# mLSTM phase: every chunk of q/k and k/v kept in SBUF and loaded once for both scan directions, with the loops unrolled

A Trainium2 kernel in raw Bass, reviewed for correctness before it was run.

## The reference

~~~python
import jax
import jax.numpy as jnp
from jax import lax
import numpy as np
D_MODEL = 1024
BATCH = 1
SEQ = 256
DEPTH = 2
DEC_BATCH = 1
DEC_SEQ = 2048
PAST_LEN = 128
GRID_W = 64
HEAD_DIM = 64
NORM_EPS = 1e-6
MLSTM_HEADS = 4
MLSTM_W = MLSTM_HEADS * HEAD_DIM
MLSTM_CHUNK = 128
CONV_K = 3
FGATE_BIAS = 3.0
GQA_Q_HEADS = 6
GQA_KV_HEADS = 2
GQA_W = GQA_Q_HEADS * HEAD_DIM
GQA_KV_W = GQA_KV_HEADS * HEAD_DIM
AXIS_DIM = HEAD_DIM // 2
ROPE_THETA = 10000.0
Q_BLOCK = 128
DIL_PATTERNS = ((128, 1), (512, 4), (2048, 16))
DIL_HEADS_PER_GROUP = 2
DIL_HEADS = DIL_HEADS_PER_GROUP * len(DIL_PATTERNS)
DIL_W = DIL_HEADS * HEAD_DIM
MIX_W = MLSTM_W + GQA_W + DIL_W
IN_SPLITS = (MLSTM_W, MLSTM_W, MLSTM_W, MLSTM_W, 4 * MLSTM_HEADS, MLSTM_W,
             GQA_W, GQA_KV_W, GQA_KV_W, GQA_W,
             DIL_W, DIL_W, DIL_W, DIL_W)
IN_COLS = sum(IN_SPLITS)
kernel_name = 'hybrid_mlstm_gqa_dilated_encoder'
F32 = jnp.float32
def rms_norm(x, g):
    xf = x.astype(F32)
    y = xf * lax.rsqrt(jnp.mean(xf * xf, axis=-1, keepdims=True) + NORM_EPS)
    return (y * g.astype(F32)).astype(x.dtype)
def head_rms(a, g):
    return a * lax.rsqrt(jnp.mean(a * a, axis=-1, keepdims=True) + NORM_EPS) * g.astype(F32)
def to_heads(a, n):
    B, T, _ = a.shape
    return a.reshape(B, T, n, -1).transpose(0, 2, 1, 3)
def from_heads(a):
    B, H, T, D = a.shape
    return a.transpose(0, 2, 1, 3).reshape(B, T, H * D)
def centred_dwconv(x, w, b):
    K = w.shape[0]
    p = K // 2
    T = x.shape[1]
    xp = jnp.pad(x, ((0, 0), (p, p), (0, 0)))
    out = xp[:, 0:T] * w[0].astype(F32)
    for j in range(1, K):
        out = out + xp[:, j:j + T] * w[j].astype(F32)
    return out + b.astype(F32)
def axial_rope(T):
    rows = T // GRID_W
    r, c = jnp.meshgrid(jnp.arange(rows), jnp.arange(GRID_W), indexing='ij')
    r = r.reshape(-1).astype(F32)
    c = c.reshape(-1).astype(F32)
    inv = ROPE_THETA ** (-jnp.arange(0, AXIS_DIM, 2, dtype=F32) / AXIS_DIM)
    ang = jnp.concatenate([r[:, None] * inv, c[:, None] * inv], axis=-1)
    return jnp.cos(ang), jnp.sin(ang)
def apply_rope(x, cos, sin):
    half = HEAD_DIM // 2
    x1, x2 = x[..., :half], x[..., half:]
    return jnp.concatenate([x1 * cos - x2 * sin, x1 * sin + x2 * cos], axis=-1)
def alibi_slopes():
    return jnp.exp2(-8.0 * jnp.arange(1, DIL_HEADS + 1, dtype=F32) / DIL_HEADS)
def mlstm_scan(q, k, v, i_pre, f_pre):
    B, H, T, Dh = q.shape
    L = MLSTM_CHUNK
    nc = T // L
    log_f = jax.nn.log_sigmoid(f_pre)
    def chunks(a):
        return jnp.moveaxis(a.reshape(B, H, nc, L, *a.shape[3:]), 2, 0)
    causal = jnp.tril(jnp.ones((L, L), dtype=bool))
    def step(carry, xs):
        C, n, m = carry
        qc, kc, vc, ic, fc = xs
        bcum = jnp.cumsum(fc, axis=-1)
        b_tot = bcum[..., -1]
        d_intra = jnp.where(causal, bcum[..., :, None] - bcum[..., None, :] + ic[..., None, :], -jnp.inf)
        d_inter = bcum + m[..., None]
        m_row = jnp.maximum(d_inter, jnp.max(d_intra, axis=-1))
        w_intra = jnp.exp(d_intra - m_row[..., None]) * jnp.einsum('bhld,bhsd->bhls', qc, kc)
        w_inter = jnp.exp(d_inter - m_row)
        num = (w_inter[..., None] * jnp.einsum('bhld,bhde->bhle', qc, C)
               + jnp.einsum('bhls,bhse->bhle', w_intra, vc))
        den = w_inter * jnp.einsum('bhld,bhd->bhl', qc, n) + jnp.sum(w_intra, axis=-1)
        h = num / jnp.maximum(jnp.abs(den), jnp.exp(-m_row))[..., None]
        g = b_tot[..., None] - bcum + ic
        m_new = jnp.maximum(b_tot + m, jnp.max(g, axis=-1))
        decay = jnp.exp(b_tot + m - m_new)
        kw = jnp.exp(g - m_new[..., None])[..., None] * kc
        C_new = decay[..., None, None] * C + jnp.einsum('bhsd,bhse->bhde', kw, vc)
        n_new = decay[..., None] * n + jnp.sum(kw, axis=2)
        return (C_new, n_new, m_new), h
    init = (jnp.zeros((B, H, Dh, Dh), F32), jnp.zeros((B, H, Dh), F32), jnp.zeros((B, H), F32))
    xs = (chunks(q), chunks(k), chunks(v), chunks(i_pre), chunks(log_f))
    _, hs = lax.scan(step, init, xs)
    return jnp.moveaxis(hs, 0, 2).reshape(B, H, T, Dh)
def mlstm_mixer(q, k, v, o, gates, z, conv_w, conv_b, out_gain):
    qk = jax.nn.silu(centred_dwconv(jnp.concatenate([q, k], axis=-1), conv_w, conv_b))
    q, k = jnp.split(qk, 2, axis=-1)
    qh = to_heads(q, MLSTM_HEADS)
    kh = to_heads(k, MLSTM_HEADS) * HEAD_DIM ** -0.5
    vh = to_heads(v, MLSTM_HEADS)
    i_f, f_f, i_b, f_b = jnp.split(jnp.swapaxes(gates, 1, 2), 4, axis=1)
    h_fwd = mlstm_scan(qh, kh, vh, i_f, f_f)
    rev = lambda t: jnp.flip(t, axis=2)
    h_bwd = rev(mlstm_scan(rev(qh), rev(kh), rev(vh), rev(i_b), rev(f_b)))
    h = jax.nn.sigmoid(to_heads(o, MLSTM_HEADS)) * (h_fwd + h_bwd)
    hn = h * lax.rsqrt(jnp.mean(h * h, axis=-1, keepdims=True) + NORM_EPS)
    return from_heads(hn) * out_gain.astype(F32) * jax.nn.silu(z)
def gqa_mixer(q, k, v, z, q_norm, k_norm, cos, sin):
    B, T, _ = q.shape
    G = GQA_Q_HEADS // GQA_KV_HEADS
    qh = apply_rope(head_rms(to_heads(q, GQA_Q_HEADS), q_norm), cos, sin) * HEAD_DIM ** -0.5
    kh = apply_rope(head_rms(to_heads(k, GQA_KV_HEADS), k_norm), cos, sin)
    vh = to_heads(v, GQA_KV_HEADS)
    nb = T // Q_BLOCK
    qb = jnp.moveaxis(qh.reshape(B, GQA_KV_HEADS, G, nb, Q_BLOCK, HEAD_DIM), 3, 0)
    def attend(qblk):
        s = jnp.einsum('bkgqd,bksd->bkgqs', qblk, kh)
        p = jax.nn.softmax(s, axis=-1)
        return jnp.einsum('bkgqs,bksd->bkgqd', p, vh)
    ob = lax.map(attend, qb)
    o = jnp.moveaxis(ob, 0, 3).reshape(B, GQA_Q_HEADS, T, HEAD_DIM)
    return from_heads(o) * jax.nn.silu(z)
def dilated_branch(q, k, v, slopes, dilation, n_side):
    B, H, T, Dh = q.shape
    S = T // dilation
    nblk = -(-S // n_side)
    pad = nblk * n_side - S
    def gather_blocks(a):
        a = jnp.swapaxes(a.reshape(B, H, S, dilation, Dh), 2, 3)
        a = jnp.pad(a, ((0, 0), (0, 0), (0, 0), (0, pad), (0, 0)))
        return a.reshape(B, H, dilation, nblk, n_side, Dh)
    qb, kb, vb = gather_blocks(q), gather_blocks(k), gather_blocks(v)
    def band(a):
        ap = jnp.pad(a, ((0, 0), (0, 0), (0, 0), (1, 1), (0, 0), (0, 0)))
        return jnp.concatenate([ap[:, :, :, :-2], ap[:, :, :, 1:-1], ap[:, :, :, 2:]], axis=4)
    kw, vw = band(kb), band(vb)
    qi = jnp.arange(n_side)[:, None]
    kj = jnp.arange(3 * n_side)[None, :]
    rel = kj - n_side - qi
    key_pos = jnp.arange(nblk)[:, None, None] * n_side + (kj - n_side)[None]
    valid = (jnp.abs(rel) <= n_side)[None] & (key_pos >= 0) & (key_pos < S)
    bias = -slopes[:, None, None, None, None] * (jnp.abs(rel) * dilation).astype(F32)
    s = jnp.einsum('bhrnqd,bhrnkd->bhrnqk', qb, kw) * HEAD_DIM ** -0.5 + bias
    s = jnp.where(valid, s, -jnp.inf)
    lse = jax.nn.logsumexp(s, axis=-1)
    o = jnp.einsum('bhrnqk,bhrnkd->bhrnqd', jnp.exp(s - lse[..., None]), vw)
    def scatter_back(a, rest):
        a = a.reshape(B, H, dilation, nblk * n_side, *rest)[:, :, :, :S]
        return jnp.swapaxes(a, 2, 3).reshape(B, H, T, *rest)
    return scatter_back(o, (Dh,)), scatter_back(lse, ())
def dilated_mixer(q, k, v, z, slopes):
    qh, kh, vh = to_heads(q, DIL_HEADS), to_heads(k, DIL_HEADS), to_heads(v, DIL_HEADS)
    outs, lses = [], []
    for g, (window, dilation) in enumerate(DIL_PATTERNS):
        sl = slice(g * DIL_HEADS_PER_GROUP, (g + 1) * DIL_HEADS_PER_GROUP)
        o_g, l_g = dilated_branch(qh[:, sl], kh[:, sl], vh[:, sl], slopes[sl], dilation, window // (2 * dilation))
        outs.append(o_g)
        lses.append(l_g)
    alpha = jax.nn.softmax(jnp.stack(lses, axis=0), axis=0)
    o = jnp.concatenate([outs[g] * alpha[g][..., None] for g in range(len(DIL_PATTERNS))], axis=1)
    return from_heads(o) * jax.nn.silu(z)
def mixer_layer(h, w_in, gate_bias, conv_w, conv_b, out_gain, q_norm, k_norm, w_out, cos, sin, slopes):
    proj = jnp.matmul(h, w_in).astype(F32)
    cuts = [int(c) for c in np.cumsum(IN_SPLITS)[:-1]]
    (mq, mk, mv, mo, mg, mz, gq, gk, gv, gz, dq, dk, dv, dz) = jnp.split(proj, cuts, axis=-1)
    a = mlstm_mixer(mq, mk, mv, mo, mg + gate_bias.astype(F32), mz, conv_w, conv_b, out_gain)
    b = gqa_mixer(gq, gk, gv, gz, q_norm, k_norm, cos, sin)
    c = dilated_mixer(dq, dk, dv, dz, slopes)
    mixed = jnp.concatenate([a, b, c], axis=-1).astype(w_out.dtype)
    return jnp.matmul(mixed, w_out)
def trunk(x, norm_pre, w_in, mlstm_gate_bias, mlstm_conv_w, mlstm_conv_b, mlstm_out_gain,
          gqa_q_norm, gqa_k_norm, w_out, norm_post):
    T = x.shape[1]
    cos, sin = axial_rope(T)
    slopes = alibi_slopes()
    for l in range(DEPTH):
        h = rms_norm(x, norm_pre[l])
        y = mixer_layer(h, w_in[l], mlstm_gate_bias[l], mlstm_conv_w[l], mlstm_conv_b[l], mlstm_out_gain[l],
                        gqa_q_norm[l], gqa_k_norm[l], w_out[l], cos, sin, slopes)
        x = x + rms_norm(y, norm_post[l]).astype(x.dtype)
    return x
def setup_inputs(seed: int = 0) -> dict:
    key = jax.random.key(seed)
    ks = jax.random.split(key, 12)
    nrm = lambda k, s: jax.random.normal(k, s, dtype=F32)
    gate_mask = jnp.asarray(np.repeat(np.array([0.0, 1.0, 0.0, 1.0], np.float32), MLSTM_HEADS))
    return {
        'x_prompt': nrm(ks[0], (BATCH, SEQ, D_MODEL)),
        'x_sample': nrm(ks[1], (DEC_BATCH, DEC_SEQ, D_MODEL)),
        'norm_pre': 1.0 + 0.02 * nrm(ks[2], (DEPTH, D_MODEL)),
        'w_in': nrm(ks[3], (DEPTH, D_MODEL, IN_COLS)) * D_MODEL ** -0.5,
        'mlstm_gate_bias': FGATE_BIAS * gate_mask + 0.1 * nrm(ks[4], (DEPTH, 4 * MLSTM_HEADS)),
        'mlstm_conv_w': nrm(ks[5], (DEPTH, CONV_K, 2 * MLSTM_W)) * CONV_K ** -0.5,
        'mlstm_conv_b': 0.02 * nrm(ks[6], (DEPTH, 2 * MLSTM_W)),
        'mlstm_out_gain': 1.0 + 0.02 * nrm(ks[7], (DEPTH, MLSTM_W)),
        'gqa_q_norm': 1.0 + 0.02 * nrm(ks[8], (DEPTH, HEAD_DIM)),
        'gqa_k_norm': 1.0 + 0.02 * nrm(ks[9], (DEPTH, HEAD_DIM)),
        'w_out': nrm(ks[10], (DEPTH, MIX_W, D_MODEL)) * MIX_W ** -0.5,
        'norm_post': 1.0 + 0.02 * nrm(ks[11], (DEPTH, D_MODEL)),
    }
def reference(x_prompt, x_sample, norm_pre, w_in, mlstm_gate_bias, mlstm_conv_w, mlstm_conv_b,
              mlstm_out_gain, gqa_q_norm, gqa_k_norm, w_out, norm_post):
    y_prompt = trunk(x_prompt, norm_pre, w_in, mlstm_gate_bias, mlstm_conv_w, mlstm_conv_b,
                     mlstm_out_gain, gqa_q_norm, gqa_k_norm, w_out, norm_post)
    y_sample = trunk(x_sample, norm_pre, w_in, mlstm_gate_bias, mlstm_conv_w, mlstm_conv_b,
                     mlstm_out_gain, gqa_q_norm, gqa_k_norm, w_out, norm_post)
    return (y_prompt, y_sample)
_drawn_inputs = setup_inputs
def setup_inputs(seed=0):
    import zlib
    import numpy as np
    out = dict(_drawn_inputs(seed))
    spreads = {}
    factors = {'gqa_q_norm': 8.0, 'gqa_k_norm': 8.0}
    for name, (base, spread) in spreads.items():
        noise = np.random.default_rng([zlib.crc32(name.encode()), seed]).standard_normal(out[name].shape)
        drawn = base * np.exp(spread * noise) if base else spread * noise
        out[name] = jnp.asarray(drawn.astype(out[name].dtype))
    for name, factor in factors.items():
        out[name] = (out[name] * factor).astype(out[name].dtype)
    return out
~~~

## The kernel before

This version passed the check below.

Parts that the change does not touch are left out, as marked.

~~~python
from contextlib import ExitStack
import numpy as np
import concourse.bass as bass
from concourse import mybir
F32 = mybir.dt.float32
F32R = mybir.dt.float32r
ALU = mybir.AluOpType
ACT = mybir.ActivationFunctionType
AX = mybir.AxisListType
P = 128
D_MODEL = 1024
KT = D_MODEL // P
SEQ, DEC_SEQ = 256, 2048
TOK = SEQ + DEC_SEQ
NT = TOK // P
NTP = SEQ // P
DEPTH = 2
HD = 64
EPS = 1e-6
DMA = 16
CT_MQ, CT_MK, CT_MV = 0, 2, 4
CT_Z, CT_MO = 6, 14
CT_GQ, CT_GK, CT_GV = 16, 19, 20
CT_GATES = 21
CT_DILATED = 22
NCT = 31
CHUNK = 384
NCH = TOK // CHUNK
GQ_HEADS, KV_HEADS = 6, 2
GQ_PER_KV = GQ_HEADS // KV_HEADS
QC = 512
NQC = DEC_SEQ // QC
DIL = ((128, 1), (512, 4), (2048, 16))
NG = len(DIL)
SIDE = 64
PADTOK = SIDE + TOK + SIDE
MH = 4
GR = MH * NT
BIG = 1.0e30
# ... lines 40 to 47 left out
CREDITS = {
# ... lines 49 to 53 left out
STORES = {"project": ((NCT + 1) // 2 + 2, NCT // 2 + 1), "prepare": (8, 8),
          "gqa": (GQ_HEADS * NQC // 2,) * 2, "finish": (NT // 2, NT // 2)}
CONSTS = {"prepare": 6, "mlstm": 1, "finish": 2}
# ... lines 57 to 63 left out
class Kernel:
# ... lines 65 to 68 left out
    def sem(self, name):
        if name not in self.sems:
            self.sems[name] = self.ctx.enter_context(self.nc.semaphore(name))
        return self.sems[name]
    def dram(self, name, shape):
        self.a[name] = self.nc.dram_tensor(name, list(shape), F32).ap()
        return self.a[name]
def sbuf(k, ctx, name, shape, dtype=F32):
    return ctx.enter_context(k.nc.sbuf_tensor(f"{name}{k.layer}", list(shape), dtype))
def psum(k, ctx, name, shape):
    return ctx.enter_context(k.nc.psum_tensor(f"{name}{k.layer}", list(shape), F32))
# ... lines 80 to 87 left out
def pre_norm(k, L, h_hi, h_lo, ident, cols):
    nc = k.nc
    NU = 3
    NB = NT // NU
# ... lines 92 to 154 left out
KW = P + 2 * SIDE
# ... lines 156 to 164 left out
ORDER = [CT_DILATED + NG * kind + g for g in range(NG) for kind in range(3)] + list(range(CT_DILATED))
DL_FIRST = 26
WHALVES = 2 * KT
WEIGHTS = NCT + WHALVES
def weights_value(L, i):
    return (L * len(range(i % 2, WEIGHTS, 2)) + i // 2 + 1) * DMA
def project(k, L, h_hi, h_lo, zeros, ident):
    nc = k.nc
    phases = k.sem("phases_stored")
    NBLK = NG * NT
    NL = 3
    NSLOT = NCT * NCH
    with ExitStack() as ctx:
# ... lines 178 to 276 left out
        def _(pe):
# ... lines 278 to 296 left out
            def turn_values(j):
                past(pe, vc_ok, NBLK, j)
                for t in range(2):
                    mm = pe.transpose(ps_v[:, t, :], kv[j % NL][:, 1, t * P:(t + 1) * P], ident)
                mm.then_inc(vt_ok, 1)
            def turn(j):
                u = j % 2
                past(pe, p_ok, NBLK, j + 1)
                past(pe, pt_ok, NBLK, j - 1)
                for h in range(2):
                    for t in range(2):
                        mm = pe.transpose(ps_t[u][:, h * 2 + t, :], sb_[u][:, h, t * P:(t + 1) * P], ident)
                mm.then_inc(turned, 1)
            def weigh(j):
                u = j % 2
# ... lines 312 to 314 left out
                for h in range(2):
                    for t in range(2):
                        mm = pe.matmul(ps_o[:, h * HD:(h + 1) * HD], pt[:, h * 2 + t, :],
                                       v_t[u][:, t, h * HD:(h + 1) * HD], start=(t == 0), stop=(t == 1))
                mm.then_inc(pv_ok, 1)
            for s in range(NSLOT):
                chunk(s)
# ... lines 322 to 327 left out
                if weighed is not None:
                    weigh(weighed)
        def evict(engine, copy, s, sem):
            pos, c = divmod(s, NCH)
            u, lo, hi = pos % 2, c * CHUNK, (c + 1) * CHUNK
            if pos >= 2:
                engine.wait_ge(stored[u], stored_before(pos))
            past(engine, done, NSLOT, s + 1)
            if not dilation(pos):
# ... lines 337 to 389 left out
        def _(dve):
# ... lines 391 to 396 left out
            def bias(j):
# ... lines 398 to 406 left out
                past(dve, lse_ok, NBLK, j - 1)
                nc.vector.tensor_reduce(nmax[u][:], sb_[u][:], AX.X, ALU.max, negate=True).then_inc(nmax_ok, 1)
            def denominators(j):
                u = j % 2
# ... lines 411 to 416 left out
            def output(j):
# ... lines 418 to 421 left out
                nc.vector.tensor_tensor(out[u][:, :, 0:HD], ps_o[:, 0:2 * HD].rearrange("p (h e) -> p h e", e=HD),
                                        bc_free(den[u][:, 2:4], HD), ALU.mult).then_inc(out_ok, 1)
            split(0)
            for s in range(NSLOT):
# ... lines 426 to 437 left out
PIECES = ((0, SEQ + 2 * QC), (SEQ + 2 * QC, TOK))
TM = 5
def prepare(k, L, gate_cols, decay, ident, cols):
    nc = k.nc
    phases = k.sem("phases_stored")
    W = PIECES[0][1]
    NJ = 4
    SMOOTH = (2, 3, 0, 1)
    TURNS = ((4, "load", CT_GV), (2, "load", CT_MV), (0, "smoothed", 0), (3, "load", CT_MV + 1), (1, "smoothed", 1))
    GROUPS = -(-NT // 4)
    TRA, TRD = (TM * GROUPS + 1) // 2, TM * GROUPS // 2
    with ExitStack() as ctx:
# ... lines 450 to 484 left out
        NA, NV = 14, 32
        NA1, NV1, NV2, NV3 = 6, 14, 20, 32
        NIN = 6
# ... lines 488 to 491 left out
        def groups(i):
            return [(i * GROUPS + g, g * 4, min(4, NT - g * 4)) for g in range(GROUPS)]
        def copy_turned(engine, copy, parity, i):
            if i is None:
                return
            if i >= 2:
                engine.wait_ge(t_stored[i % 2], (L * ((TM + 1 - i % 2) // 2) + i // 2) * DMA)
            for g, tile, n in groups(i):
                if g % 2 == parity:
                    if g == (i + 1) * GROUPS - 1:
                        engine.wait_ge((tr_dve, tr_act)[parity], L * (TRD, TRA)[parity] + (g - 1) // 2 + 1)
                    engine.wait_ge(turned, L * TM * GROUPS + g + 1)
                    copy(t_out[i % 2][:, tile:tile + n, :], tr[g % 2][:, 0:n, :]).then_inc((tr_act, tr_dve)[parity], 1)
        def ends_of(t, d):
# ... lines 506 to 509 left out
        def _(sp):
# ... lines 511 to 528 left out
            def store_smooth(j):
                sp.wait_ge(smooth_ok, L * NJ + j + 1)
                if j < 2:
                    sp.dma_start(k.a["mqk"][4 + j], y[j % 2][:]).then_inc(y_stored[j % 2], DMA)
                else:
                    for e_ in range(2):
                        rows = slice(e_ * HD, (e_ + 1) * HD)
                        sp.dma_start(k.a["mqk"][(j - 2) * 2 + e_, rows], y[j % 2][rows, :]).then_inc(y_stored[j % 2], DMA)
            def store_turn(i):
                if i is not None:
# ... lines 539 to 543 left out
            def ends_to_heads():
# ... lines 545 to 548 left out
                for d in range(2):
                    sp.dma_start(m_in[d][:], k.a["gate_ends"][d].rearrange("(h c) x -> h c x", h=MH)).then_inc(hop, DMA)
            def stabilisers_to_chunks():
                sp.wait_ge(sv, L * NV + NV2)
                for d in range(2):
                    sp.dma_start(k.a["gate_m"][d].rearrange("(h c) -> h c", h=MH), m_out[d][:]).then_inc(hop, DMA)
                sp.wait_ge(hop, (L * 8 + 6) * DMA)
                for d in range(2):
# ... lines 557 to 568 left out
            load_smooth(0)
            sp.dma_start(par[:], k.a["conv_par"][at(L)].rearrange("a p c j -> p (a c) j")).then_inc(const_in, DMA)
            sp.dma_start(gain[:], k.a["gain_qk"][at(L)].rearrange("a p c -> p (a c)")).then_inc(const_in, DMA)
            for dst, src in ((sm_scale, "cv_scale"), (blk, "head_ones"), (rot, "rope_swap"), (scale, "rq_scale")):
                sp.dma_start(dst[:], k.a[src]).then_inc(const_in, DMA)
            sp.dma_start(bias[:], k.a["gate_bias"][at(L)].rearrange("a p c -> p (a c)")).then_inc(g_in, DMA)
            sp.dma_start(carries[:], k.a["carries"]).then_inc(g_in, DMA)
            for d in range(2):
# ... lines 577 to 602 left out
        def _(act):
# ... lines 604 to 651 left out
            def gate_weights():
# ... lines 653 to 659 left out
                assert st.n == NA
            act.wait_ge(const_in, consts_value(L, "prepare"))
            for j in range(NJ):
                square(j, 0)
# ... lines 664 to 681 left out
        def _(dve):
# ... lines 683 to 776 left out
            def gate_carries():
# ... lines 778 to 782 left out
                assert st.n == NV3, st.n
            dve.wait_ge(const_in, consts_value(L, "prepare"))
            nc.vector.tensor_tensor(gain[:], gain[:], scale[:], ALU.mult).then_inc(gain_ok, 1)
            dve.wait_ge(gain_ok, L + 1)
# ... lines 787 to 806 left out
        @block.gpsimd
        def _(pool):
            pool.wait_ge(table_in, (L + 1) * 2 * DMA)
            for j in range(NJ):
                for u, (a, z) in enumerate(PIECES):
                    pool.wait_ge(qn_ok, item(j, u) + 1)
                    if j:
                        pool.wait_ge(lo_ok, item(j - 1, u) + 1)
                    nc.gpsimd.tensor_tensor(t1[u][:], qn[u][:], cos[:, a:z], ALU.mult).then_inc(t1_ok, 1)
        @block.tensor
        def _(pe):
# ... lines 818 to 834 left out
            def turn(i):
# ... lines 836 to 845 left out
                for g, tile, n in groups(i):
                    if g >= 2:
                        pe.wait_ge((tr_act, tr_dve)[g % 2], L * (TRA, TRD)[g % 2] + g // 2)
                    for t in range(n):
                        mm = pe.transpose(tr[g % 2][:, t, :], tile_src[:, (tile + t) * P:(tile + t + 1) * P], ident)
                    mm.then_inc(turned, 1)
            pe.wait_ge(const_in, consts_value(L, "prepare"))
            for j in range(NJ):
                sum_squares(j, 0)
# ... lines 855 to 862 left out
            for d in range(2):
                for i, t in enumerate((a_, wi, em, kws)):
                    mm = pe.transpose(tr[d][:, i, 0:GR], t[d][:], ident[0:GR, 0:GR])
                mm.then_inc(g_turned, 1)
def attend_gqa(k, L, ident, cols, zeros, w_hi, w_lo):
    nc = k.nc
    phases = k.sem("phases_stored")
    NKT = DEC_SEQ // P
    LEAD = 4
    with ExitStack() as ctx:
# ... lines 873 to 900 left out
        SAMPLE = GQ_HEADS * NQC
        ITEMS = [(i // NQC, i % NQC, False) for i in range(SAMPLE)]
        for p in reversed(range(GQ_HEADS)):
            ITEMS.insert(4 * p + 2, (p, NQC, True))
        NI = len(ITEMS)
        TILES = [(o, kt) for o, (_, _, prompt) in enumerate(ITEMS) for kt in range(NTP if prompt else NKT)]
        NTILE = len(TILES)
        FIRST = [TILES.index((o, 0)) for o in range(NI)] + [NTILE]
        MAXES = [(o, n) for o, (_, _, prompt) in enumerate(ITEMS) for n in range(NTP if prompt else NKT)]
        NMAX = len(MAXES)
        HEADSTART = NKT + LEAD
        NFILL, NFILLQ, NFILLV = 5 * KV_HEADS, NQC + 4, NQC + 4 + KV_HEADS
        RPIECE = HD
# ... lines 914 to 922 left out
        def key_tile(f):
            o, kt = TILES[f]
            return kt if ITEMS[o][2] else NTP + kt
        def past(engine, sem, total, n):
            if n > 0:
                engine.wait_ge(sem, L * total + n)
        def by_dve(f):
            return f % 4 == 3
        def low_ready(engine, f):
            if by_dve(f):
                past(engine, plo_dve, NTILE // 4, f // 4 + 1)
            elif f >= 0:
                past(engine, plo_pool, NTILE - NTILE // 4, f - f // 4 + 1)
        SPLIT_AT = [24 * i + 3 for i in range(WHALVES)]
# ... lines 937 to 944 left out
        def _(sp):
# ... lines 946 to 970 left out
            for g in range(2):
                v_cols = slice(4 * P + g * HD, 4 * P + (g + 1) * HD)
                sp.dma_start(v[g][:], k.a["tokmaj"][:, v_cols].rearrange("(n p) d -> p n d", p=P)).then_inc(v_in, DMA)
            for o in range(2, NQC + 1):
                load(o)
# ... lines 976 to 993 left out
        def _(pe):
            pe.wait_ge(kv_in, (L + 1) * 4 * DMA)
            def max_product(m):
# ... lines 997 to 1004 left out
                pe.matmul(ps_x[m % 2][:, 0:w], q_hi2[c][:, q * P:(q + 1) * P], k_both[h // GQ_PER_KV][:, key0:key0 + w],
                          start=True, stop=True).then_inc(max_done, 1)
            def max_rows(o):
                past(pe, nmax_ok, NI, o + 1)
                for q in range(width(o) // P):
                    mm = pe.matmul(ps_m[0:2, q * P:(q + 1) * P], nmax[o % 2][:, q, :], ident_r[:], start=True, stop=True)
                mm.then_inc(row_done, 1)
            def scores(f):
                o, kt = TILES[f]
                h, c, _ = ITEMS[o]
# ... lines 1015 to 1017 left out
                if kt == 0:
                    past(pe, row_ok, NI, o + 1)
                pe.matmul(ps_s[f % 2][:, 0:w], k_one[g][:, tile], q_lom[c][:, 0:w], start=False, stop=True).then_inc(scored, 1)
            def weigh(f):
                o, kt = TILES[f]
# ... lines 1023 to 1033 left out
            pe.wait_ge(kone_in, (L + 1) * 2 * DMA)
            pe.wait_ge(fill, (L + 1) * NFILL)
            pe.wait_ge(fill_v, (L + 1) * NFILLV)
            max_rows(0)
# ... lines 1038 to 1048 left out
        def _(act):
            def exp_tile(f):
                w, r = width(TILES[f][0]), f % 4
                past(act, scored, NTILE, f + 1)
                past(act, pv_done, NTILE, f - 3)
                nc.scalar.activation(p_hi[r][:, 0:w], ps_s[f % 2][:, 0:w], ACT.Exp).then_inc(phi_ok, 1)
                low_ready(act, f - 2)
                nc.scalar.activation(prob[f % 2][:, 0:w], ps_s[f % 2][:, 0:w], ACT.Exp).then_inc(exped, 1)
            def row(o):
                c, w = ITEMS[o][1], width(o)
# ... lines 1059 to 1074 left out
            for f in range(NTILE):
# ... lines 1076 to 1078 left out
                if f in SPLIT_AT:
# ... lines 1080 to 1082 left out
                    nc.scalar.copy(w_hi[:, t, half], w_raw[(NCT + i) % 2][:]).then_inc(whi_ok, 1)
        def low_half(engine, vector, f, sem):
            w, r = width(TILES[f][0]), f % 4
            past(engine, exped, NTILE, f + 1)
# ... lines 1087 to 1089 left out
        @block.gpsimd
        def _(pool):
            for f in range(NTILE):
                if not by_dve(f):
# ... lines 1094 to 1101 left out
        def _(dve):
            def maximum(m):
# ... lines 1104 to 1109 left out
                if n == nq * nk - 1:
                    past(dve, max_read, NMAX, m + 1)
                    nc.vector.tensor_reduce(nmax[o % 2][:, 0:nq, 0], mx[o % 2][:, 0:nq, 0:nk], AX.X, ALU.max,
                                            negate=True).then_inc(nmax_ok, 1)
            def pieces(o):
                return width(o) // RPIECE
# ... lines 1116 to 1131 left out
                    since = f - FIRST[o + 1] - (6 if ITEMS[o][2] else 2)
                    if 0 <= since < pieces(o):
                        reciprocal(o, since)
                        if since == pieces(o) - 1:
                            output(o)
            for c in range(NQC + 1):
                nc.vector.memset(q_lom[c][HD:P, :].bitcast(F32), 0.0).then_inc(fill_v, 1)
            for u in range(2):
                nc.vector.memset(nmax[u][:].bitcast(F32), 0.0).then_inc(fill_v, 1)
            nc.vector.tensor_copy(ident_r[:], ident).then_inc(fill_v, 1)
            dve.wait_ge(fill_v, L * NFILLV + NFILLQ)
            for m in range(HEADSTART):
                maximum(m)
            for g in range(KV_HEADS):
                dve.wait_ge(fill, L * NFILL + 4 * KV_HEADS + g + 1)
                nc.vector.tensor_tensor(v_lo[g][:, :, 0:HD], v[g][:], v_hi[g][:, :, 0:HD].bitcast(F32), ALU.subtract).then_inc(fill_v, 1)
            for f in range(NTILE + 12):
                if 1 <= f <= NTILE and by_dve(f - 1):
                    low_half(dve, nc.vector, f - 1, plo_dve)
                for m in maxes_at(f):
                    maximum(m)
                finishing(f)
def mlstm(k, L, gate_cols, decay):
    nc = k.nc
    phases = k.sem("phases_stored")
    NU = 3
    NB = NT // NU
    with ExitStack() as ctx:
        def six(name, shape):
            return [[sbuf(k, ctx, f"ml_{name}{u}{d}", shape) for d in range(2)] for u in range(NU)]
        qk, kv, mb = six("qk", [P, 6, P]), six("kv", [P, 2 * MH, HD + 1]), six("mb", [P, MH, P])
        h_out, at_, kw = six("h", [P, MH, HD]), six("at", [P, MH, P]), six("kw", [P, MH, HD])
        arg, w, nd, den = (pair(k, ctx, "ml_" + x, s) for x, s in (
            ("arg", [P, MH, P]), ("w", [P, MH, P]), ("nd", [P, MH, HD + 1]), ("den", [P, MH])))
        state = pair(k, ctx, "ml_state", [P, 2, HD + 1])
        causal = sbuf(k, ctx, "ml_causal", [P, 2, P])
        ps_s = [psum(k, ctx, f"ml_ps_s{d}", [P, MH, P]) for d in range(2)]
        ps_i = [psum(k, ctx, f"ml_ps_i{d}", [P, 512]) for d in range(2)]
        ps_n = [psum(k, ctx, f"ml_ps_n{d}", [P, 512]) for d in range(2)]
        ps_c = [psum(k, ctx, f"ml_ps_c{d}", [P, 512]) for d in range(2)]
        loaded = [[k.sem(f"ml_loaded{u}{d}") for d in range(2)] for u in range(NU)]
        stored = [[k.sem(f"ml_stored{u}{d}") for d in range(2)] for u in range(NU)]
        const_in = k.sem("consts_in")
        fill, arg_ok, w_ok, s_ok, at_ok, kw_ok, mm_ok, chain, h_ok, state_ok, nd_ok = (
            k.sem("ml_" + s) for s in ("fill", "arg_ok", "w_ok", "s_ok", "at_ok", "kw_ok", "mm_ok", "chain",
                                       "h_ok", "state_ok", "nd_ok"))
        block = ctx.enter_context(nc.Block())
        W = HD + 1
        NFILL = 2 + 2 * NU
        NLOAD = 3
        def chunk(b, u, d):
            return b * NU + u if d == 0 else b * -NU + (NT - 1 - u)
        def number(b, u, d):
            return (L * NB + b) * (2 * NU) + u * 2 + d
        def gate(which, d, c):
            t = gate_cols[:, d * 4 + which, :].rearrange("p (h c) -> p h c", c=NT)
            return t[:, :, at(c)].rearrange("p h x -> p (h x)")
        def heads(ps):
            return ps[:, 0:MH * W].rearrange("p (h e) -> p h e", e=W)
        def slots(engine, early, late):
            early(0, 0)
            with engine.Fori(0, NB - 1) as b:
                for u in range(NU):
                    early(b + (u + 1) // NU, (u + 1) % NU)
                    late(b, u)
            for u in range(NU):
                if u + 1 < NU:
                    early(NB - 1, u + 1)
                late(NB - 1, u)
        @block.sync
        def _(sp):
            sp.dma_start(causal[:], k.a["causal"]).then_inc(const_in, DMA)
            def loads(b, u):
                for d in range(2):
                    c = chunk(b, u, d)
                    sp.wait_ge(mm_ok, number(b, u, d) + 1)
                    tok, s = at(c * P, P), loaded[u][d]
                    sp.dma_start(qk[u][d][:], k.a["mqk"][:, :, tok].rearrange("c p t -> p c t")).then_inc(s, DMA)
                    M = k.a["gate_M"][d].rearrange("(h c) l -> c h l", c=NT)[at(c)].rearrange("c h l -> (c h) l")
                    sp.dma_start(mb[u][d][:], M.partition_broadcast(P)).then_inc(s, DMA)
                    sp.dma_start(kv[u][d][:, :, 0:HD],
                                 k.a["tokmaj"][tok, 0:2 * MH * HD].rearrange("t (h e) -> t h e", e=HD)).then_inc(s, DMA)
            def stores(b, u):
                for d in range(2):
                    sp.wait_ge(h_ok, number(b, u, d) + 1)
                    sp.dma_start(rows_of(k.a["mh"][d], chunk(b, u, d) * P, P, 0, MH * HD),
                                 h_out[u][d][:].rearrange("p h e -> p (h e)")).then_inc(stored[u][d], DMA)
            for u in range(NU):
                loads(0, u)
            with sp.Fori(0, NB - 1) as b:
                for u in range(NU):
                    loads(b + 1, u)
                    stores(b, u)
            for u in range(NU):
                stores(NB - 1, u)
            for u in range(NU):
                for d in range(2):
                    sp.wait_ge(stored[u][d], (L + 1) * NB * DMA + DMA)
            sp.sem_inc(phases, 1)
        @block.gpsimd
        def _(pool):
            with pool.Fori(0, NB) as b:
                pool.wait_ge(const_in, consts_value(L, "mlstm"))
                for u in range(NU):
                    for d in range(2):
                        m = number(b, u, d)
                        pool.wait_ge(loaded[u][d], (L * NB + b + 1) * NLOAD * DMA)
                        pool.wait_ge(w_ok, m + 1)
                        mask = causal[:, d, :].unsqueeze(1).to_broadcast([P, MH, P])
                        nc.gpsimd.tensor_tensor(arg[d][:], mask, mb[u][d][:], ALU.subtract).then_inc(arg_ok, 1)
                        pool.wait_ge(mm_ok, m + 1)
                        nc.gpsimd.tensor_tensor(kw[u][d][:], kv[u][d][:, 0:MH, 0:HD], bc_free(gate(3, d, chunk(b, u, d)), HD),
                                                ALU.mult).then_inc(kw_ok, 1)
        @block.scalar
        def _(act):
            with act.Fori(0, NB) as b:
                for u in range(NU):
                    for d in range(2):
                        m = number(b, u, d)
                        act.wait_ge(arg_ok, m + 1)
                        act.wait_ge(at_ok, m + 1)
                        a = gate_cols[:, d * 4, :]
                        for h in range(MH):
                            ins = nc.scalar.activation(w[d][:, h, :], arg[d][:, h, :], ACT.Exp,
                                                       bias=a[:, at(chunk(b, u, d) + h * NT)])
                        ins.then_inc(w_ok, 1)
        @block.vector
        def _(dve):
            for d in range(2):
                nc.vector.memset(state[d][:], 0.0).then_inc(fill, 1)
                for u in range(NU):
                    nc.vector.memset(kv[u][d][:, MH:, HD:W], 1.0).then_inc(fill, 1)
            dve.wait_ge(fill, (L + 1) * NFILL)
            def weigh_scores(b, u):
                for d in range(2):
                    m = number(b, u, d)
                    dve.wait_ge(w_ok, m + 1 + 2)
                    dve.wait_ge(s_ok, m + 1)
                    dve.wait_ge(mm_ok, m + 1)
                    nc.vector.tensor_tensor(at_[u][d][:], w[d][:], ps_s[d][:], ALU.mult).then_inc(at_ok, 1)
            def outputs(b, u):
                for d in range(2):
                    m, c = number(b, u, d), chunk(b, u, d)
                    st = Steps(dve, chain, m * 4)
                    dve.wait_ge(mm_ok, m + 1 + 2 * NU)
                    st.mark(nc.vector.tensor_tensor(nd[d][:], heads(ps_i[d]), bc_free(gate(1, d, c), W), ALU.mult))
                    for pr in range(2):
                        for e in range(2):
                            rows = slice(e * HD, (e + 1) * HD)
                            ins = nc.vector.scalar_tensor_tensor(
                                out=state[d][rows, pr, :], in0=state[d][rows, pr, :], scalar=decay[rows, d, pr, at(c)],
                                in1=heads(ps_c[d])[rows, pr * 2 + e, :], op0=ALU.mult, op1=ALU.add)
                    ins.then_inc(state_ok, 1)
                    st.join()
                    nc.vector.tensor_tensor(nd[d][:], nd[d][:], heads(ps_n[d]), ALU.add).then_inc(nd_ok, 1)
                    dve.wait_ge(nd_ok, m + 1 + 2)
                    dcol = nd[d][:, :, HD:W].rearrange("p h x -> p (h x)")
                    st.mark(nc.vector.scalar_tensor_tensor(out=den[d][:], in0=dcol, scalar=-1.0, in1=dcol,
                                                           op0=ALU.mult, op1=ALU.max))
                    st.join()
                    st.mark(nc.vector.tensor_tensor(den[d][:], den[d][:], gate(2, d, c), ALU.max))
                    st.join()
                    st.mark(nc.vector.reciprocal(den[d][:], den[d][:]))
                    st.join()
                    dve.wait_ge(stored[u][d], (L * NB + b) * DMA + DMA)
                    nc.vector.tensor_tensor(h_out[u][d][:], nd[d][:, :, 0:HD], bc_free(den[d][:], HD),
                                            ALU.mult).then_inc(h_ok, 1)
            slots(dve, weigh_scores, outputs)
        @block.tensor
        def _(pe):
            pe.wait_ge(fill, (L + 1) * NFILL)
            def scores(b, u):
                for d in range(2):
                    m = number(b, u, d)
                    pe.wait_ge(loaded[u][d], (L * NB + b + 1) * NLOAD * DMA)
                    pe.wait_ge(at_ok, m + 1)
                    for pr in range(2):
                        mm = pe.matmul(ps_s[d][:, pr * 2:pr * 2 + 2, :], qk[u][d][:, 4 + pr, :], qk[u][d][:, pr * 2:pr * 2 + 2, :],
                                       start=True, stop=True)
                    mm.then_inc(s_ok, 1)
            def products(b, u):
                for d in range(2):
                    m = number(b, u, d)
                    pe.wait_ge(state_ok, m + 1)
                    for h in range(MH):
                        pe.matmul(ps_i[d][:, h * W:(h + 1) * W], qk[u][d][:, h, :], state[d][:, h // 2, :],
                                  start=True, stop=True)
                    pe.wait_ge(kw_ok, m + 1)
                    for pr in range(2):
                        both = slice(pr * 2, pr * 2 + 2)
                        pe.matmul(ps_c[d][:, pr * 2 * W:(pr + 1) * 2 * W], kw[u][d][:, both, :].rearrange("p e f -> p (e f)"),
                                  kv[u][d][:, MH + pr * 2:MH + pr * 2 + 2, :].rearrange("p e f -> p (e f)"), start=True, stop=True)
                    pe.wait_ge(at_ok, m + 1 + 2)
                    pe.wait_ge(nd_ok, m + 1)
                    for h in range(MH):
                        mm = pe.matmul(ps_n[d][:, h * W:(h + 1) * W], at_[u][d][:, h, :], kv[u][d][:, MH + h, :], start=True, stop=True)
                    mm.then_inc(mm_ok, 1)
            slots(pe, scores, products)
NZ = 8
def finish(k, L, ident, cols, w_hi, w_lo):
    nc = k.nc
    phases = k.sem("phases_stored")
    with ExitStack() as ctx:
        gpost = sbuf(k, ctx, "fi_gpost", [P, D_MODEL])
        mgain = sbuf(k, ctx, "fi_mgain", [P, 2])
        x = pair(k, ctx, "fi_x", [P, D_MODEL])
        z = pair(k, ctx, "fi_z", [P, NZ + 2, P])
        e = sbuf(k, ctx, "fi_e", [P, NZ + 2, P])
        gq = pair(k, ctx, "fi_gq", [P, 3, P])
        hm = pair(k, ctx, "fi_hm", [P, 2, MH, HD])
        dl = pair(k, ctx, "fi_dl", [P, NG, 2, HD + 1])
        od = sbuf(k, ctx, "fi_od", [P, NG, 2, HD])
        eo = sbuf(k, ctx, "fi_eo", [P, MH, HD])
        hsq = sbuf(k, ctx, "fi_hsq", [P, MH, HD])
        hst = sbuf(k, ctx, "fi_hst", [P, 3, MH])
        al = sbuf(k, ctx, "fi_al", [P, 2, 2, NG])
        am = sbuf(k, ctx, "fi_am", [P, 2, 2])
        m_hi = pair(k, ctx, "fi_mhi", [P, KT, P], F32R)
        m_lo = pair(k, ctx, "fi_mlo", [P, KT, P], F32R)
        mix = sbuf(k, ctx, "fi_mix", [P, KT, P])
        y = sbuf(k, ctx, "fi_y", [P, D_MODEL])
        xo = pair(k, ctx, "fi_xo", [P, D_MODEL])
        yst = sbuf(k, ctx, "fi_yst", [P, 4])
        ps_y = [psum(k, ctx, f"fi_ps_y{u}", [P, D_MODEL]) for u in range(2)]
        ps_o = psum(k, ctx, "fi_ps_o", [P, 512])
        ps_h = psum(k, ctx, "fi_ps_h", [P, 4, P])
        ps_d = psum(k, ctx, "fi_ps_d", [P, 4, P])
        const_in = k.sem("consts_in")
# ... lines 1360 to 1369 left out
        NB = NT // 2
        NLOAD = 3 + NG
        NCHAIN = 9
# ... lines 1373 to 1376 left out
        def exists(b, c):
            return not isinstance(b, int) or 0 <= c < NT
        def slots(engine, slot):
            for c in range(-2, 1):
                slot(0, c)
# ... lines 1382 to 1387 left out
        def _(sp):
            def loads(b, c, prompt):
# ... lines 1390 to 1392 left out
                s, tok = loaded[u], at(n * P, P)
                sp.dma_start(z[u][:], k.a["proj"][CT_Z:CT_Z + NZ + 2, :, tok].rearrange("c p t -> p c t")).then_inc(s, DMA)
                sp.dma_start(hm[u][:].rearrange("p d h e -> p d (h e)"), k.a["mh"][:, tok, :].rearrange("d t e -> t d e")).then_inc(s, DMA)
                sp.dma_start(gq[u][:], k.a["gqo"].rearrange("(c h) d t -> (h d) c t", h=2)[:, :, tok]).then_inc(s, DMA)
                for g, (_, dil) in enumerate(DIL):
                    s0, s1 = (0, SEQ) if prompt else (SEQ, TOK)
                    seq = k.a["dil_out"][g][s0:s1, :].rearrange("(r j) e -> j r e", r=dil)
                    j0 = (n * (P // dil)) if prompt else (n - NTP) * (P // dil)
                    sp.dma_start(dl[u][:, g].rearrange("p h e -> p (h e)"), seq[at(j0, P // dil)]).then_inc(s, DMA)
            def load_x(b, c):
                sp.dma_start(x[c % 2][:], rows_of(k.a["x"], (b * 2 + c) * P, P, 0, D_MODEL)).then_inc(x_in[c % 2], DMA)
# ... lines 1404 to 1413 left out
            loads(0, 1, True)
            sp.dma_start(gpost[:], k.a["gain_post"][at(L), :].partition_broadcast(P)).then_inc(const_in, DMA)
            sp.dma_start(mgain[:], k.a["gain_mlstm"][at(L)].rearrange("a p c -> p (a c)")).then_inc(const_in, DMA)
            load_x(0, 0)
            load_x(0, 1)
            slots(sp, slot)
            for u in range(2):
                sp.wait_ge(stored[u], stored_value(L, "finish", u, NB))
            sp.sem_inc(phases, 1)
        @block.gpsimd
        def _(pool):
            def gate(b, c):
                u, m = c % 2, number(b, c)
                pool.wait_ge(loaded[u], (uses(b, c) + 1) * NLOAD * DMA)
                nc.gpsimd.tensor_tensor(hm[u][:, 0], hm[u][:, 0], hm[u][:, 1], ALU.add).then_inc(hs_ok, 1)
                pool.wait_ge(sig_ok, m + 1)
                nc.gpsimd.tensor_tensor(z[u][:, 0:NZ], z[u][:, 0:NZ], e[:, 0:NZ], ALU.mult).then_inc(z_ok, 1)
            def mix_gq(b, c):
                u, m = c % 2, number(b, c)
                pool.wait_ge(z_ok, m + 2)
                pool.wait_ge(lo_ok, m + 1)
                nc.gpsimd.tensor_tensor(mix[:, 2:5, :], gq[u][:], z[u][:, 2:5, :], ALU.mult).then_inc(gqz_ok, 1)
            def residual(b, c):
                u, m = c % 2, number(b, c)
                pool.wait_ge(yn_ok, m + 1)
                pool.wait_ge(x_in[u], (uses(b, c) + 1) * DMA)
                pool.wait_ge(stored[u], stored_value(L, "finish", u, b + c // 2))
                nc.gpsimd.tensor_tensor(xo[u][:], x[u][:], y[:], ALU.add).then_inc(x_ok, 1)
            def slot(b, c):
                if exists(b, c + 1):
# ... lines 1444 to 1450 left out
        def _(act):
            def log_part(b, c):
                u, m = c % 2, number(b, c)
                st = Steps(act, sig_chain, m * 2)
                act.wait_ge(loaded[u], (uses(b, c) + 1) * NLOAD * DMA)
                act.wait_ge(z_ok, m + 1)
                act.wait_ge(o_ok, m + 1)
# ... lines 1458 to 1498 left out
        def _(dve):
            dve.wait_ge(const_in, consts_value(L, "finish"))
            def normalise(b, c):
                u, m = c % 2, number(b, c)
# ... lines 1503 to 1510 left out
                st.mark(nc.vector.tensor_tensor(hsq[:], eo[:], eo[:], ALU.mult))
                nc.vector.tensor_tensor(al[:, 0], lse, bc_free(am[:, 0, :], NG), ALU.subtract).then_inc(lse_ok, 1)
                st.join()
                nc.vector.tensor_reduce(hst[:, 0, :], hsq[:], AX.X, ALU.add).then_inc(hss_ok, 1)
# ... lines 1515 to 1524 left out
                dve.wait_ge(hrs_ok, m + 1)
                nc.vector.tensor_tensor(hm[u][:, 0], eo[:], bc_free(hst[:, 2, :], HD), ALU.mult).then_inc(hn_ok, 1)
                return st
            def gate_mixed(b, c, st):
# ... lines 1529 to 1560 left out
        def _(pe):
            def turn_o(b, c):
                pe.wait_ge(sig_ok, number(b, c) + 1)
                for j in range(2):
                    mm = pe.transpose(ps_o[:, j * P:(j + 1) * P], e[:, NZ + j, :], ident)
                mm.then_inc(o_ok, 1)
            def turn_heads(b, c):
                pe.wait_ge(hn_ok, number(b, c) + 1)
# ... lines 1569 to 1571 left out
                for g in range(NG):
                    mm = pe.transpose(ps_d[:, g, :], od[:, g].rearrange("p h e -> p (h e)"), ident)
                mm.then_inc(turned, 1)
            def multiply(b, c, half):
                u, cols_ = c % 2, slice(half * 512, (half + 1) * 512)
# ... lines 1577 to 1592 left out
def constants():
# ... lines 1594 to 1601 left out
    c["cos"] = np.ascontiguousarray(np.tile(np.cos(ang).T, (4, 1)).astype(np.float32))
    c["sin"] = np.ascontiguousarray(np.tile(np.sin(ang).T, (4, 1)).astype(np.float32))
# ... lines 1604 to 1610 left out
    c["rq_scale"] = np.tile(np.array([s[0], s[0], s[0], 1.0], np.float32), (P, 1))
    c["cv_scale"] = np.tile(np.array([1.0, 1.0, s[0], s[0]], np.float32), (P, 1))
# ... lines 1613 to 1688 left out
def laid_out(inputs):
    f = {n: np.ascontiguousarray(np.asarray(v)) for n, v in inputs.items()}
    D = f["w_in"].shape[0]
# ... lines 1692 to 1700 left out
    qk = np.stack([np.tile(f["gqa_q_norm"], (1, 2))] * 3 + [np.tile(f["gqa_k_norm"], (1, 2))], axis=-1)
# ... lines 1702 to 1712 left out
def kernel(**inputs):
# ... lines 1714 to 1717 left out
    arrays = {n: nc.dram_tensor(f"in_{n}", list(v.shape), F32, kind="ExternalInput").ap() for n, v in data.items()}
    arrays["y"] = nc.dram_tensor("y", [TOK, D_MODEL], F32, kind="ExternalOutput").ap()
# ... lines 1720 to 1723 left out
~~~

## The change

The forward and backward scans of the mLSTM phase visit the same 18 chunks, so each chunk's `qk` and `kv` tiles are given a permanent place in SBUF and fetched from DRAM once instead of twice. The first nine slots load all 18 chunks, nine from each end; the later nine slots fetch only the `mb` rows. Because these tiles are never reused within a layer, their loads are issued ahead of the wait on `mm_ok`. The runtime loops become Python loops so that chunk indices are constants, and `loaded_value` gives the new cumulative semaphore values.

~~~diff
--- before.py
+++ after.py
@@ -1158,9 +1158,11 @@
     NB = NT // NU
     with ExitStack() as ctx:
         def six(name, shape):
             return [[sbuf(k, ctx, f"ml_{name}{u}{d}", shape) for d in range(2)] for u in range(NU)]
-        qk, kv, mb = six("qk", [P, 6, P]), six("kv", [P, 2 * MH, HD + 1]), six("mb", [P, MH, P])
+        qk = [sbuf(k, ctx, f"ml_qk{c}", [P, 6, P]) for c in range(NT)]
+        kv = sbuf(k, ctx, "ml_kv", [P, NT, 2 * MH, HD + 1])
+        mb = six("mb", [P, MH, P])
         h_out, at_, kw = six("h", [P, MH, HD]), six("at", [P, MH, P]), six("kw", [P, MH, HD])
         arg, w, nd, den = (pair(k, ctx, "ml_" + x, s) for x, s in (
             ("arg", [P, MH, P]), ("w", [P, MH, P]), ("nd", [P, MH, HD + 1]), ("den", [P, MH])))
         state = pair(k, ctx, "ml_state", [P, 2, HD + 1])
@@ -1176,50 +1178,51 @@
             k.sem("ml_" + s) for s in ("fill", "arg_ok", "w_ok", "s_ok", "at_ok", "kw_ok", "mm_ok", "chain",
                                        "h_ok", "state_ok", "nd_ok"))
         block = ctx.enter_context(nc.Block())
         W = HD + 1
-        NFILL = 2 + 2 * NU
-        NLOAD = 3
+        NFILL = 3
+        NLOAD = 3 * (NT // 2) // NU + (NT // 2) // NU
         def chunk(b, u, d):
-            return b * NU + u if d == 0 else b * -NU + (NT - 1 - u)
+            return b * NU + u if d == 0 else NT - 1 - (b * NU + u)
+        def loaded_value(b):
+            n = b + 1
+            return (L * NLOAD + n + 2 * min(n, NT // 2 // NU)) * DMA
         def number(b, u, d):
             return (L * NB + b) * (2 * NU) + u * 2 + d
         def gate(which, d, c):
             t = gate_cols[:, d * 4 + which, :].rearrange("p (h c) -> p h c", c=NT)
             return t[:, :, at(c)].rearrange("p h x -> p (h x)")
         def heads(ps):
             return ps[:, 0:MH * W].rearrange("p (h e) -> p h e", e=W)
-        def slots(engine, early, late):
+        def slots(early, late):
             early(0, 0)
-            with engine.Fori(0, NB - 1) as b:
+            for b in range(NB):
                 for u in range(NU):
-                    early(b + (u + 1) // NU, (u + 1) % NU)
+                    if (b, u) != (NB - 1, NU - 1):
+                        early(b + (u + 1) // NU, (u + 1) % NU)
                     late(b, u)
-            for u in range(NU):
-                if u + 1 < NU:
-                    early(NB - 1, u + 1)
-                late(NB - 1, u)
         @block.sync
         def _(sp):
             sp.dma_start(causal[:], k.a["causal"]).then_inc(const_in, DMA)
             def loads(b, u):
                 for d in range(2):
-                    c = chunk(b, u, d)
+                    c, s = chunk(b, u, d), loaded[u][d]
+                    tok = at(c * P, P)
+                    if b * NU + u < NT // 2:
+                        sp.dma_start(qk[c][:], k.a["mqk"][:, :, tok].rearrange("c p t -> p c t")).then_inc(s, DMA)
+                        sp.dma_start(kv[:, c, :, 0:HD],
+                                     k.a["tokmaj"][tok, 0:2 * MH * HD].rearrange("t (h e) -> t h e", e=HD)).then_inc(s, DMA)
                     sp.wait_ge(mm_ok, number(b, u, d) + 1)
-                    tok, s = at(c * P, P), loaded[u][d]
-                    sp.dma_start(qk[u][d][:], k.a["mqk"][:, :, tok].rearrange("c p t -> p c t")).then_inc(s, DMA)
                     M = k.a["gate_M"][d].rearrange("(h c) l -> c h l", c=NT)[at(c)].rearrange("c h l -> (c h) l")
                     sp.dma_start(mb[u][d][:], M.partition_broadcast(P)).then_inc(s, DMA)
-                    sp.dma_start(kv[u][d][:, :, 0:HD],
-                                 k.a["tokmaj"][tok, 0:2 * MH * HD].rearrange("t (h e) -> t h e", e=HD)).then_inc(s, DMA)
             def stores(b, u):
                 for d in range(2):
                     sp.wait_ge(h_ok, number(b, u, d) + 1)
                     sp.dma_start(rows_of(k.a["mh"][d], chunk(b, u, d) * P, P, 0, MH * HD),
                                  h_out[u][d][:].rearrange("p h e -> p (h e)")).then_inc(stored[u][d], DMA)
             for u in range(NU):
                 loads(0, u)
-            with sp.Fori(0, NB - 1) as b:
+            for b in range(NB - 1):
                 for u in range(NU):
                     loads(b + 1, u)
                     stores(b, u)
             for u in range(NU):
@@ -1229,23 +1232,23 @@
                     sp.wait_ge(stored[u][d], (L + 1) * NB * DMA + DMA)
             sp.sem_inc(phases, 1)
         @block.gpsimd
         def _(pool):
-            with pool.Fori(0, NB) as b:
-                pool.wait_ge(const_in, consts_value(L, "mlstm"))
+            pool.wait_ge(const_in, consts_value(L, "mlstm"))
+            for b in range(NB):
                 for u in range(NU):
                     for d in range(2):
                         m = number(b, u, d)
-                        pool.wait_ge(loaded[u][d], (L * NB + b + 1) * NLOAD * DMA)
+                        pool.wait_ge(loaded[u][d], loaded_value(b))
                         pool.wait_ge(w_ok, m + 1)
                         mask = causal[:, d, :].unsqueeze(1).to_broadcast([P, MH, P])
                         nc.gpsimd.tensor_tensor(arg[d][:], mask, mb[u][d][:], ALU.subtract).then_inc(arg_ok, 1)
                         pool.wait_ge(mm_ok, m + 1)
-                        nc.gpsimd.tensor_tensor(kw[u][d][:], kv[u][d][:, 0:MH, 0:HD], bc_free(gate(3, d, chunk(b, u, d)), HD),
+                        nc.gpsimd.tensor_tensor(kw[u][d][:], kv[:, chunk(b, u, d), 0:MH, 0:HD], bc_free(gate(3, d, chunk(b, u, d)), HD),
                                                 ALU.mult).then_inc(kw_ok, 1)
         @block.scalar
         def _(act):
-            with act.Fori(0, NB) as b:
+            for b in range(NB):
                 for u in range(NU):
                     for d in range(2):
                         m = number(b, u, d)
                         act.wait_ge(arg_ok, m + 1)
@@ -1258,10 +1261,9 @@
         @block.vector
         def _(dve):
             for d in range(2):
                 nc.vector.memset(state[d][:], 0.0).then_inc(fill, 1)
-                for u in range(NU):
-                    nc.vector.memset(kv[u][d][:, MH:, HD:W], 1.0).then_inc(fill, 1)
+            nc.vector.memset(kv[:, :, MH:, HD:W], 1.0).then_inc(fill, 1)
             dve.wait_ge(fill, (L + 1) * NFILL)
             def weigh_scores(b, u):
                 for d in range(2):
                     m = number(b, u, d)
@@ -1295,39 +1297,40 @@
                     st.join()
                     dve.wait_ge(stored[u][d], (L * NB + b) * DMA + DMA)
                     nc.vector.tensor_tensor(h_out[u][d][:], nd[d][:, :, 0:HD], bc_free(den[d][:], HD),
                                             ALU.mult).then_inc(h_ok, 1)
-            slots(dve, weigh_scores, outputs)
+            slots(weigh_scores, outputs)
         @block.tensor
         def _(pe):
             pe.wait_ge(fill, (L + 1) * NFILL)
             def scores(b, u):
                 for d in range(2):
                     m = number(b, u, d)
-                    pe.wait_ge(loaded[u][d], (L * NB + b + 1) * NLOAD * DMA)
+                    pe.wait_ge(loaded[u][d], loaded_value(b))
                     pe.wait_ge(at_ok, m + 1)
                     for pr in range(2):
-                        mm = pe.matmul(ps_s[d][:, pr * 2:pr * 2 + 2, :], qk[u][d][:, 4 + pr, :], qk[u][d][:, pr * 2:pr * 2 + 2, :],
+                        mm = pe.matmul(ps_s[d][:, pr * 2:pr * 2 + 2, :], qk[chunk(b, u, d)][:, 4 + pr, :], qk[chunk(b, u, d)][:, pr * 2:pr * 2 + 2, :],
                                        start=True, stop=True)
                     mm.then_inc(s_ok, 1)
             def products(b, u):
                 for d in range(2):
                     m = number(b, u, d)
                     pe.wait_ge(state_ok, m + 1)
                     for h in range(MH):
-                        pe.matmul(ps_i[d][:, h * W:(h + 1) * W], qk[u][d][:, h, :], state[d][:, h // 2, :],
+                        pe.matmul(ps_i[d][:, h * W:(h + 1) * W], qk[chunk(b, u, d)][:, h, :], state[d][:, h // 2, :],
                                   start=True, stop=True)
                     pe.wait_ge(kw_ok, m + 1)
                     for pr in range(2):
                         both = slice(pr * 2, pr * 2 + 2)
                         pe.matmul(ps_c[d][:, pr * 2 * W:(pr + 1) * 2 * W], kw[u][d][:, both, :].rearrange("p e f -> p (e f)"),
-                                  kv[u][d][:, MH + pr * 2:MH + pr * 2 + 2, :].rearrange("p e f -> p (e f)"), start=True, stop=True)
+                                  kv[:, chunk(b, u, d), MH + pr * 2:MH + pr * 2 + 2, :].rearrange("p e f -> p (e f)"),
+                                  start=True, stop=True)
                     pe.wait_ge(at_ok, m + 1 + 2)
                     pe.wait_ge(nd_ok, m + 1)
                     for h in range(MH):
-                        mm = pe.matmul(ps_n[d][:, h * W:(h + 1) * W], at_[u][d][:, h, :], kv[u][d][:, MH + h, :], start=True, stop=True)
+                        mm = pe.matmul(ps_n[d][:, h * W:(h + 1) * W], at_[u][d][:, h, :], kv[:, chunk(b, u, d), MH + h, :], start=True, stop=True)
                     mm.then_inc(mm_ok, 1)
-            slots(pe, scores, products)
+            slots(scores, products)
 NZ = 8
 def finish(k, L, ident, cols, w_hi, w_lo):
     nc = k.nc
     phases = k.sem("phases_stored")
~~~

## The check

The check is the build for the chip, then a run in the instruction-level simulator with its race detector on. The run must end, and the outputs must be finite and agree with the reference within bounds. The ways it can end:

A. it passes
B. a data race: two accesses to the same memory (SBUF, PSUM or DRAM) that nothing orders, a PSUM bank conflict among them
C. a semaphore race: a wait that different increments can meet, or an increment or clear that is not ordered with a wait and can change what the wait sees
D. deadlock or hang: instructions wait on each other for ever, whether the build finds the cycle, the simulator stops, or the run times out
E. NaN or inf turns up in an output or on the way
F. wrong values: finite, but they differ from the reference by more than the check allows
G. a read of memory that was never written or still holds another tile's data, or an access out of bounds
H. the build refuses the kernel: no space, an operand or instruction that the hardware rules do not allow, or a check of the builder such as low-precision accumulation
I. the chip stops the program with an error

## The review, before the run

Sizes used: NT = 18, NU = 3, NB = 6. By the way consumers wait, `mm_ok` carries 6 credits, and `w_ok`, `at_ok` and `nd_ok` carry 2 each.

**Load counts.** `loaded[u][d]` gets three DMAs for b = 0..2 and one for b = 3..5, which is 12 per layer. `NLOAD` is 27//3 + 9//3 = 12. `loaded_value` gives 3, 6, 9, 10, 11, 12 times 16. The totals match.

**Chunks loaded by the other direction.** Slot s ≥ 9 in direction d uses a chunk loaded at slot 17−s by direction 1−d, on another semaphore. PE and Pool each waited for that semaphore at the earlier slot, in their own program order. Safe.

**Order of increments on `loaded[u][d]`.** This deserves the least trust. Previously all three loads followed `sp.wait_ge(mm_ok, number(b, u, d) + 1)`, so batch b+1 could not increment the semaphore before batch b was consumed. Now the `qk[c]` and `kv[:, c, :, 0:HD]` loads precede that wait, yet still increment `s`.

On SP at L = 0, `loads(0, 0..2)` pass on credits, since they need at most 6. `loads(1, 0)` follows at once. For d = 0 it issues `qk[3]` and `kv[:, 3]` on `loaded[0][0]`, and only then waits for `mm_ok` ≥ 7.

Five DMAs can therefore be in flight on `loaded[0][0]`: qk[0], kv[0], mb[0][0], qk[3] and kv[3]. Pool and PE wait for `loaded_value(0)` = 48, and three full DMAs or a mixture of partial counts can reach it. qk[0], kv[0] and qk[3] suffice while `mb[0][0]` is still landing, and Pool then reads it in `mask, mb[u][d][:], ALU.subtract`. Sharing SP's queue does not help: the Trainium skill's DMA page says completion is not FIFO per issuing engine and asks for one semaphore per in-flight slot.

The other early loads have hidden ordering:
- `loads(1, 0)`, d = 1 follows `mm_ok` ≥ 7, the products of (0,0,0). PE first ran `scores(0, 1)`, whose `at_ok` waits need `weigh_scores(0, 0)` for both directions, hence Pool's wait on `loaded[0][1]`.
- `loads(1, 1)` follows `stores(0, 0)`. Its `h_ok` comes after DVE's `weigh_scores(0, 1)`, so Pool and PE have passed their waits for slot 1.
- Later slots repeat that argument. Only the first prefetch, before any store, is open; it recurs in layer 1.

**`mb` reuse.** The write still waits for `mm_ok`; the previous products needed `kw`, which Pool issues after reading `mb`. Safe.

**`kv` ones column.** One memset writes column 64 and the DMAs write columns 0 to 63. `NFILL` = 2 + 1 = 3 matches. PE waits for `fill`. Safe.

**Loop rewrite.** `slots` keeps the old order and skips only the early part past the end. SP's load/store order is unchanged, so no new wait cycle appears. Integer indices through `at` were already used in the peeled iterations. `chunk` computes the same values.

**PSUM.** Bank assignments and their waits are unchanged. The `kv` slices stay contiguous over 130 columns.

**Space.** `qk` is 18 × 3072 = 55296 bytes per partition and `kv` is 37440. With the other tiles the phase takes about 141968 bytes. If `w_hi` and `w_lo` stay alive across it at 65536 together, the sum is about 207.5 KB of roughly 213 KB, before `gate_cols` (2304), `decay`, `ident` and small constants. That is tight; the allocation scope is not shown, so a refusal cannot be excluded.

**Numerics.** The arithmetic is unchanged, so wrong values could come only from the early wait.

Chances: A 0.12, B 0.10, C 0.60, D 0.02, E 0.01, F 0.02, G 0.02, H 0.10, I 0.01.

Forecast: C

## The result

The version failed with a semaphore race.

~~~text
SemaphoreRace: SP (I-18673) increments semaphore 220:ml_loaded00 from 48 to 64 and is not ordered after Pool (I-18840)'s wait for it >= 48, which can be met by SP (I-18649) (incremented it to 16), SP (I-18650) (incremented it to 32), SP (I-18652) (incremented it to 48) and also by SP (I-18650) (incremented it to 32), SP (I-18652) (incremented it to 48) and this update: on hardware the wait may pass after either.
~~~

## The repair

A later version passed the same check. Against the failing version:

~~~diff
--- before.py
+++ after.py
@@ -1201,23 +1201,23 @@
                         early(b + (u + 1) // NU, (u + 1) % NU)
                     late(b, u)
         @block.sync
         def _(sp):
             sp.dma_start(causal[:], k.a["causal"]).then_inc(const_in, DMA)
             def loads(b, u):
                 for d in range(2):
                     c, s = chunk(b, u, d), loaded[u][d]
                     tok = at(c * P, P)
+                    sp.wait_ge(mm_ok, number(b, u, d) + 1)
                     if b * NU + u < NT // 2:
                         sp.dma_start(qk[c][:], k.a["mqk"][:, :, tok].rearrange("c p t -> p c t")).then_inc(s, DMA)
                         sp.dma_start(kv[:, c, :, 0:HD],
                                      k.a["tokmaj"][tok, 0:2 * MH * HD].rearrange("t (h e) -> t h e", e=HD)).then_inc(s, DMA)
-                    sp.wait_ge(mm_ok, number(b, u, d) + 1)
                     M = k.a["gate_M"][d].rearrange("(h c) l -> c h l", c=NT)[at(c)].rearrange("c h l -> (c h) l")
                     sp.dma_start(mb[u][d][:], M.partition_broadcast(P)).then_inc(s, DMA)
             def stores(b, u):
                 for d in range(2):
                     sp.wait_ge(h_ok, number(b, u, d) + 1)
                     sp.dma_start(rows_of(k.a["mh"][d], chunk(b, u, d) * P, P, 0, MH * HD),
                                  h_out[u][d][:].rearrange("p h e -> p (h e)")).then_inc(stored[u][d], DMA)
             for u in range(NU):
                 loads(0, u)
~~~

## Which parts matter

Each of these was run through the same check:

- only the part of the repair at lines 1210 to 1210 (from `if b * NU + u < NT // 2:`) of the failing version: passed the check
- only the part of the repair at lines 1214 to 1214 (from `sp.wait_ge(mm_ok, number(b, u, d) + 1)`) of the failing version: failed with a semaphore race, as before

## Why

The fault is in `loads`, where the new `qk[c]` and `kv[:, c, :, 0:HD]` loads stand above `sp.wait_ge(mm_ok, number(b, u, d) + 1)`. They were placed there because their tiles are never reused within a layer. They still end in `.then_inc(s, DMA)` on `loaded[u][d]`, a semaphore that consumers read as a cumulative count. The wait had done two jobs: it protected the reused buffers, and it kept increments for batch b+1 away from waits for batch b.

The instruction numbers can be counted out. In the first nine slots `loads` emits four SP instructions per direction: the `qk` load, the `kv` load, the wait and the `mb` load. Slot (0,0), d = 0, gives I-18649 (`qk[0]`), I-18650 (`kv[:, 0]`), the wait, and I-18652 (`mb[0][0]`). These are the three updates in the message, and the gap at 18651 fits the wait. The three slots of b = 0 take 3 × 2 × 4 = 24 instructions, so I-18673 is the first instruction of `loads(1, 0)`, d = 0. It loads `qk[3]` and raises `ml_loaded00` from 48 to 64.

Nothing holds that load back. The waits for b = 0 need `mm_ok` of at most 6, which the starting credits meet. The wait for `mm_ok` ≥ 7 comes only after `qk[3]` and `kv[:, 3]` have been issued.

Pool waits for `loaded_value(0)` = (0 + 1 + 2·1)·16 = 48. That value should mean that the three loads of slot (0,0) have landed. With `qk[3]` in flight, `kv[:, 0]`, `mb[0][0]` and `qk[3]` also make 48 while `qk[0]` is missing; this is the second set the tool prints. PE waits for the same value in `scores`, before its matmuls.

The repair moves the `mm_ok` wait above all the loads. The two partial runs separate its halves:
- Adding the wait at line 1210 alone passed, with the old wait still in place below it.
- Removing the wait at line 1214 alone failed as before.

So the added wait is the cure. Deleting the old one only drops a duplicate.

It is a real cure. `mm_ok` ≥ 7 needs the six credits plus the products of slot (0,0), d = 0. PE passed its `loaded[0][0]` wait in `scores(0, 0)` before those products. The products also wait for `kw_ok`, which Pool raises after its own `loaded[0][0]` wait. Both readers of 48 are therefore past their waits before `qk[3]` can increment.

The price is that the early loads now wait for a slot to be consumed. A separate semaphore for each chunk's resident `qk` and `kv` loads should also separate the counts and keep the prefetch, if enough semaphores are free (not run); one shared by successive batches, as `loaded[u][d]` is, would leave `qk[3]` able to fill the count for `qk[0]` and `kv[:, 0]`.

The tool reports one race only. By the code the later prefetches are ordered through other waits, and the same opening recurs in layer 1; no run shows either point by itself.

## On a chip

It could do harm on a chip: DMAs need not finish in issue order, and two in flight on one semaphore can fill the count between them, which the Trainium skill's DMA page reports as stale reads observed on trn2. Here PE could multiply with `qk[0]` not fully landed, or Pool could subtract an incomplete `mb[0][0]`, giving wrong values without an error. How often `qk[3]`, issued 24 SP instructions after `qk[0]`, would overtake is not shown.

## The review in hindsight

The review named the cause, the semaphore, the trip and the letter. The deciding step was to ask what else the moved wait had ordered: "Previously all three loads followed `sp.wait_ge(mm_ok, number(b, u, d) + 1)`, so batch b+1 could not increment the semaphore before batch b was consumed." It then put numbers to it: five DMAs able to be in flight on `loaded[0][0]`, against a wait for 48.

Its example set was `qk[0]`, `kv[0]` and `qk[3]` with `mb[0][0]` missing, while the tool printed the set with `qk[0]` missing. Both follow from the same opening.

It also narrowed the fault to the first prefetch by following `at_ok` and `h_ok` back to Pool's and PE's waits. That agrees with the one increment the tool named, though a single message does not prove the others safe.

The doubt about space, left at 0.10, is closed by the result: the build went through, and the repaired version passed with the same allocations.

## What to carry to other kernels

When a load is moved above a wait because its buffer is no longer reused, check what else that wait ordered, above all the increments of the load's completion semaphore. A cumulative count on a semaphore shared by several DMAs cannot be trusted while a later DMA that the count does not include can increment it before the ones it counts have landed; here the old wait ruled that out by holding the later loads until every reader of the earlier value had passed. Add up everything that can be in flight on the semaphore and compare it with the smallest pending wait. One cure is to keep the ordering wait in front of every load that increments it; another, as the Trainium skill's DMA page advises, is to use one semaphore per in-flight slot.
